# A change to a kernel

A Trainium2 kernel in raw Bass. Each change is traced through the code before it is run; then its result is given, and at the end why.

## The inputs

From the reference program:

~~~python
D_MODEL = 1024
BATCH = 1
SEQ = 256
DEPTH = 1
GRID_W = 64
CTX_LEN = 256
N_MIXERS = 2
N_HEADS = 16
HEAD_DIM = D_MODEL // N_HEADS
NA_MAX_ROWS = 8
NA_COLS = 16
POOL_SIZES = (2, 4, 8, 16)
N_POOL_GROUPS = len(POOL_SIZES)
POOL_GROUP_DIM = D_MODEL // N_POOL_GROUPS
N_EXPERTS = 32
TOP_K = 4
D_EXPERT = D_MODEL
SWIGLU_LIMIT = 7.0
SWIGLU_ALPHA = 1.702
RMS_EPS = 1e-6
N_ATTN_LAYERS = (DEPTH + N_MIXERS - 1) // N_MIXERS
N_POOL_LAYERS = DEPTH // N_MIXERS
kernel_name = 'hybrid_natten_pool_moe_dit'
_drawn_inputs = setup_inputs
def setup_inputs(seed: int = 0) -> dict:
    key = jax.random.key(seed)
    ks = jax.random.split(key, 20)
    f32 = jnp.float32
    D = D_MODEL
    nrm = lambda k, shape, s: jax.random.normal(k, shape, f32) * s
    return {
        'x': nrm(ks[0], (BATCH, SEQ, D), 1.0),
        'c': nrm(ks[1], (BATCH, D), 1.0),
        'ctx': nrm(ks[2], (BATCH, CTX_LEN, D), 1.0),
        'c_ctx': nrm(ks[3], (D,), 1.0),
        'ada_w': nrm(ks[4], (DEPTH, D, 6 * D), 0.5 * D ** -0.5),
        'ada_b': nrm(ks[5], (DEPTH, 6 * D), 0.02),
        'norm_g': 1.0 + nrm(ks[6], (DEPTH, 4, D), 0.05),
        'na_w_qkv': nrm(ks[7], (N_ATTN_LAYERS, D, 3 * D), D ** -0.5),
        'na_w_o': nrm(ks[8], (N_ATTN_LAYERS, D, D), D ** -0.5),
        'na_rpb': nrm(ks[9], (N_ATTN_LAYERS, N_HEADS, 2 * NA_MAX_ROWS - 1, 2 * NA_COLS - 1), 0.1),
        'pool_w': nrm(ks[10], (N_POOL_LAYERS, N_POOL_GROUPS, POOL_GROUP_DIM, POOL_GROUP_DIM), POOL_GROUP_DIM ** -0.5),
        'pool_b': nrm(ks[11], (N_POOL_LAYERS, N_POOL_GROUPS, POOL_GROUP_DIM), 0.02),
        'pool_scale': 1.0 + nrm(ks[12], (N_POOL_LAYERS, D), 0.1),
        'moe_w_router': nrm(ks[13], (DEPTH, D, N_EXPERTS), D ** -0.5),
        'moe_b_router': nrm(ks[14], (DEPTH, N_EXPERTS), 0.01),
        'moe_w_up': nrm(ks[15], (DEPTH, N_EXPERTS, D, 2 * D_EXPERT), D ** -0.5),
        'moe_b_up': nrm(ks[16], (DEPTH, N_EXPERTS, 2 * D_EXPERT), 0.02),
        'moe_w_down': nrm(ks[17], (DEPTH, N_EXPERTS, D_EXPERT, D), D_EXPERT ** -0.5),
        'moe_b_down': nrm(ks[18], (DEPTH, N_EXPERTS, D), 0.02),
    }
def setup_inputs(seed=0):
    import zlib
    import numpy as np
    out = dict(_drawn_inputs(seed))
    spreads = {}
    factors = {'na_rpb': 4.332, 'moe_b_up': 8.0, 'moe_b_down': 8.0, 'moe_b_router': 2.778}
    for name, (base, spread) in spreads.items():
        noise = np.random.default_rng([zlib.crc32(name.encode()), seed]).standard_normal(out[name].shape)
        drawn = base * np.exp(spread * noise) if base else spread * noise
        out[name] = __import__('jax').numpy.asarray(drawn.astype(out[name].dtype))
    for name, factor in factors.items():
        out[name] = (out[name] * factor).astype(out[name].dtype)
    return out
~~~

## The kernel

This version passes the check below. Parts that the changes do not touch are left out, as marked.

~~~python
from contextlib import ExitStack
import concourse.bass as bass
import numpy as np
from concourse import mybir
from concourse.alu_op_type import AluOpType as ALU
F32 = mybir.dt.float32
F32R = mybir.dt.float32r
BF16 = mybir.dt.bfloat16
I32 = mybir.dt.int32
ACT = mybir.ActivationFunctionType
AX = mybir.AxisListType
P = 128
D = 1024
TOK = 256
CTX = 256
KC = D // P
HEADS, HD = 16, 64
GRID_W, ROWS, WIN = 64, 4, 16
RPB_ROWS, RPB_COLS = 15, 31
E, TOPK = 32, 4
SLOTS = 64
MAX_EXTRA = (TOK * TOPK) // SLOTS - 1
NCOL = E + MAX_EXTRA + 1
EPS = 1e-6
NEG = -1.0e30
NOT_A_LOGIT = -3.0e38
LIMIT, ALPHA = 7.0, 1.702
HALF = 512
RING = 12
ADA0, QK, VV, ADA1, ADA2, WO, EXP = 0, 8, 16, 20, 28, 36, 40
PER, UPS = 6, 4
BIAS_SLOTS, BIAS_ROWS = 10, 6
def build(nc, x, c, ctx_in, c_ctx, ada_w, ada_b, norm_g, w_qkv, w_o, rpb, w_router, b_router,
          w_up, b_up, w_down, b_down, out):
    with ExitStack() as st:
        def sb(name, shape, dt=F32):
            return st.enter_context(nc.sbuf_tensor(name, shape, dt))
        def also(name, shape):
            with nc.sbuf_tensor(name, shape, F32R) as tensor:
                return tensor
        def sem(name):
            return st.enter_context(nc.semaphore(name))
        pair = [st.enter_context(nc.psum_tensor(f"pair{i}", [P, 2, HALF], F32)) for i in range(4)]
        bank = [pair[i // 2][:, i % 2, :] for i in range(8)]
        ring_low = also("ring_low", [P, RING, 2048])
        ring = sb("ring", [P, RING, 2048])
        tokens = sb("tokens", [P, 4, D])
        bias = tokens[:, :, :].rearrange("p a d -> p (a d)")[:, 0:BIAS_SLOTS * BIAS_ROWS * GRID_W].rearrange(
            "p (b c) -> p b c", c=BIAS_ROWS * GRID_W)
        hT_low_mem = also("hT_low", [P, KC * 512])
        hT_low = hT_low_mem[:, :].rearrange("p (k t) -> p k t", k=KC)
        hT_mem = sb("hT_mem", [P, KC * 512])
        hT = hT_mem[:, :].rearrange("p (k t) -> p k t", k=KC)
        oT = hT_mem[:, 0:2048].rearrange("p (k t) -> p k t", k=KC)
        acc = hT_mem[:, 2048:4096].rearrange("p (t d) -> p t d", t=2)
        kT_mem = sb("kT_mem", [P, KC * 512])
        kT = kT_mem[:, :].rearrange("p (k t) -> p k t", k=KC)
        x1 = kT_mem[:, 0:2048].rearrange("p (t d) -> p t d", t=2)
        x1T = kT_mem[:, 2048:4096].rearrange("p (k t) -> p k t", k=KC)
        q_mem = sb("q_mem", [P, KC * TOK])
        qT = q_mem[:, :].rearrange("p (k t) -> p k t", k=KC)
        h2 = q_mem[:, :].rearrange("p (t d) -> p t d", t=2)
# ... lines 63 to 81 left out
        mod_high, mod = [], []
# ... lines 83 to 91 left out
        adab = sb("adab", [P, 3, HALF])
# ... lines 93 to 103 left out
        ident = sb("ident", [P, P])
        ones = sb("ones", [P, P])
        before = sb("before", [P, P])
        sel = sb("sel", [P, 2, P])
        pmod = sb("pmod", [P, 1])
# ... lines 109 to 124 left out
        rinv = sb("rinv", [P, 2, 2])
        wr = sb("wr", [P, KC, E])
        br = sb("br", [P, E])
        bup = tokens[0:E, 0:2, :].rearrange("p a d -> p (a d)")
        xe = hT_mem[:, 0:HALF]
        bup_parts = tokens[:, 2, :].bitcast(BF16)[0:3 * E, :]
        bup_part = hT_mem[0:E, 2048:3072].bitcast(BF16)
        bdown = tokens[0:E, 3, :]
        rank_e, gate_e2 = small[:, 6:8, :], small[:, 4:6, :]
        rT, blocks, first = mod[1][0:E, 0:TOK], mod[1][0:E, 256:260], mod[1][0:E, 260:261]
        owner, base, place, inside = (mod[1][0:E, a:a + NCOL] for a in (320, 384, 448, 512))
        owner3 = mod[1][0:3 * E, 576:576 + NCOL]
        bsel = mod[1][0:3 * E, 640:640 + SLOTS // 2].bitcast(BF16)
        gate_slot = sb("gate_slot", [P, 1])
        rank_col = sb("rank_col", [P, 2, NCOL])
        gate_col = sb("gate_col", [P, 2, NCOL])
        block_no = sb("block_no", [E, NCOL])
        whose_i = sb("whose_i", [1, NCOL], I32)
        ends_i = sb("ends_i", [1, E], I32)
        slot_in = [sem(f"slot_in{i}") for i in range(RING)]
        expert_in = [sem(f"expert_in{j}") for j in range(PER)]
        ring_free = sem("ring_free")
# ... lines 147 to 156 left out
        dve_step = sem("dve_step")
        adab_zero = sem("adab_zero")
        c_sig, c_silu, c_T, cond_ready = sem("c_sig"), sem("c_silu"), sem("c_T"), sem("cond_ready")
        rows_ready, bc_done = sem("rows_ready"), sem("bc_done")
# ... lines 161 to 164 left out
        bias_ready, bias_used = sem("bias_ready"), sem("bias_used")
        s_done, max_ready, exp_ready = sem("s_done"), sem("max_ready"), sem("exp_ready")
# ... lines 167 to 176 left out
        counts_done, blocks_ready, first_done = sem("counts_done"), sem("blocks_ready"), sem("first_done")
        owner_ready, rT_done, rT_ready, tables_done = sem("owner_ready"), sem("rT_done"), sem("rT_ready"), sem("tables_done")
        tables_ready, rank_ready, bsel_ready, bup_split = sem("tables_ready"), sem("rank_ready"), sem("bsel_ready"), sem("bup_split")
# ... lines 180 to 183 left out
        sig_ready, pre_ready, act_ready = sem("sig_ready"), sem("pre_ready"), sem("act_ready")
        aT_low, aT_high, aT_dve, aT_act = sem("aT_low"), sem("aT_high"), sem("aT_dve"), sem("aT_act")
        y_ready, y_split, slot_gates = sem("y_ready"), sem("y_split"), sem("slot_gates")
        part_done, acc_done = sem("part_done"), sem("acc_done")
        gated, fin_ready = sem("gated"), sem("fin_ready")
        def chunk_here(eng, n):
            eng.wait_ge(slot_in[n % RING], 16 * (n // RING + 1))
        def expert_chunk_here(eng, e, j):
            eng.wait_ge(expert_in[j], e * 16 + 16)
        def expert_chunk(j):
            s = (EXP + 2 * j) % RING
            return ring[:, s:s + 2, :].rearrange("p s n -> p (s n)")
        def proj_here(eng, i):
            if i % 8 == 7:
                eng.wait_ge(split_used, i + 1)
            else:
                eng.wait_ge(proj_done, i + 1 - i // 8)
        def step_columns(s):
            what, k = s // KC, s % KC
            if what < 2:
                return (QK + k) % RING, slice(D * what, D * what + D)
            return (VV + k // 2) % RING, slice(D * (k % 2), D * (k % 2) + D)
        def token_rows(src):
            return src[0].rearrange("(t p) d -> p t d", p=P)
        def by_row(t):
            return t.rearrange("p (r c) -> p r c", c=GRID_W)
        def backwards(t):
            return by_row(t)[:, :, ::-1]
        def wchunk(n):
            return ring[:, n % RING, :]
        def wpair(n, i):
            return ring[:, (n + i // 2) % RING, D * (i % 2):D * (i % 2) + D]
        def load_bias(eng, h):
            s = h % BIAS_SLOTS
            for half in range(2):
# ... lines 219 to 221 left out
                eng.dma_start(dst.rearrange("p (i c) -> p i c", i=BIAS_ROWS), src).then_inc(in_bias[s], 16)
        def number_of_blocks(eng):
            eng.wait_ge(tables_ready, 1)
            return eng.value_load(ends_i[0:1, E - 1:E], min_val=E, max_val=E + MAX_EXTRA)
        LAST_BANKS = ((6, 7), (0, 1))
        TR_BANK = [2 + i % 6 for i in range(8)]
        BC1 = [(0, 0), (0, 1), (0, 2), (0, 3)]
        DUOS = HEADS
        MASK_AT = [5 + i for i in range(HEADS - BIAS_SLOTS)]
        BC_AT = [1, 3, 5, 7]
# ... lines 232 to 234 left out
        def _(sp):
# ... lines 236 to 274 left out
                load(n)
            up_2k = w_up[0].rearrange("e (j p k) n -> e j p (k n)", p=P, k=2)
            down_4k = w_down[0].rearrange("e (j p k) n -> e j p (k n)", p=P, k=4)
            def load_expert(e, j):
                src = (up_2k[bass.ds(e, 1), j] if j < UPS else down_4k[bass.ds(e, 1), j - UPS])
                sp.dma_start(expert_chunk(j), src.rearrange("a p n -> (a p) n")).then_inc(expert_in[j], 16)
            def expert(e, blocks_before):
                for j in range(PER):
                    sp.wait_ge(ring_free, blocks_before * PER + (EXP - PER + j + 1))
                    load_expert(e, j)
            for j in range(PER):
                sp.wait_ge(ring_free, EXP - RING + 2 * j + 2)
                load_expert(0, j)
            sp.wait_ge(tables_ready, 1)
            with sp.Fori(1, E) as e:
                blocks_before = sp.value_load(ends_i[0:1, bass.ds(e - 1, 1)], min_val=1, max_val=E + MAX_EXTRA)
                expert(e, blocks_before)
            for t in range(2):
                for i in range(2):
                    h = slice(HALF * i, HALF * i + HALF)
# ... lines 295 to 382 left out
        def _(sc):
# ... lines 384 to 464 left out
            def take_part_logit(t):
                sc.wait_ge(part_logit_done, t + 1)
                s.activation(part_logit[:, t, :], bank[4 + 2 * t][:, 0:P], ACT.Copy).then_inc(part_logit_ready, 1)
            sc.wait_ge(s_done, DUOS)
            sc.dma_start(x1, token_rows(x)).then_inc(in_res, 16)
            sc.wait_ge(bias_used, DUOS)
            sc.dma_start(bup, b_up[0]).then_inc(in_bup, 16)
            sc.dma_start(bdown, b_down[0]).then_inc(in_bdown, 16)
            for t in range(2):
                if t == 1:
# ... lines 475 to 497 left out
            def take_xT(b):
                sc.wait_ge(xeT_done, b + 1)
                s.activation(xT, bank[3][:, :].rearrange("p (j s) -> p j s", j=4), ACT.Copy).then_inc(xT_ready, 1)
# ... lines 501 to 506 left out
            def block_step(b, is_first=False):
                sc.wait_ge(combT_done, b + 1)
                if not is_first:
                    sc.wait_ge(combT_ready, b)
                    sc.wait_ge(y_split, b)
                s.activation(comb_gates, bank[4][:, 0:TOK], ACT.Copy, accum_out=gate_slot[:, :]).then_inc(slot_gates, 1)
                sc.wait_ge(glu_ready, b + 1)
                s.activation(sig, glu, ACT.Sigmoid, scale=ALPHA).then_inc(sig_ready, 1)
                take_xe(b + 1)
                sc.wait_ge(aT_high, b + 1)
                s.activation(aT[:, 2:4, :], bank[4][:, 0:TOK].rearrange("p (j s) -> p j s", j=2),
                             ACT.Copy).then_inc(aT_act, 1)
                take_xT(b + 1)
                sc.wait_ge(ring_free, b * PER + (EXP + PER))
                sc.wait_ge(slot_gates, b + 1)
                if not is_first:
                    sc.wait_ge(part_done, b * 4 + 4)
                s.activation(y_high, bank[2][:, :], ACT.Copy, scale=gate_slot[:, 0:1]).then_inc(y_ready, 1)
# ... lines 525 to 534 left out
        def _(ve):
            d = nc.vector
            steps = [0]
            def step(ins):
                ins.then_inc(dve_step, 1)
                steps[0] += 1
                ve.wait_ge(dve_step, steps[0])
# ... lines 542 to 546 left out
            ve.wait_ge(consts, 9)
            d.tensor_scalar(sel[:, 0, :], ones[:, :], 1.0, pmod[:, 0:1], ALU.subtract, ALU.is_equal)
            step(d.tensor_scalar(sel[:, 1, :], ones[:, :], pmod[:, 0:1], None, ALU.is_equal))
            def mean_squares(k, src, cols):
                d.tensor_scalar(ms[:, k, 0:cols], src, 1.0 / D, EPS, ALU.mult, ALU.add).then_inc(ms_ready, 1)
            for part in range(2):
                ve.wait_ge(ssq_ready, 2 * part + 2)
# ... lines 554 to 683 left out
            for i in range(2):
                ve.wait_ge(bc_done, 4 + i + 1)
                h = slice(HALF * i, HALF * i + HALF)
                d.scalar_tensor_tensor(scale2[:, h], bank[i][:, :], 1.0, gain[:, h], ALU.add, ALU.mult).then_inc(bc_dve, 1)
            ve.wait_ge(in_bup, 16)
            step(d.tensor_copy(bup_parts[0:E, :], bup))
            step(d.tensor_tensor(bup, bup, bup_parts[0:E, :], ALU.subtract))
            step(d.tensor_copy(bup_part, bup))
            step(d.tensor_tensor(bup, bup, bup_part, ALU.subtract))
# ... lines 693 to 744 left out
            def make_comb(ranks, gates, b):
                for t in range(2):
                    ins = d.tensor_scalar(comb[:, t, :, :], slot_no[:, :, :], ranks[:, t, bass.ds(b, 1)],
                                          gates[:, t, bass.ds(b, 1)], ALU.is_equal, ALU.mult)
                ins.then_inc(comb_ready, 1)
            def make_bsel(b):
                d.tensor_copy(bsel, owner3[:, bass.ds(b, 1)].to_broadcast([3 * E, SLOTS])).then_inc(bsel_ready, 1)
# ... lines 752 to 758 left out
                d.tensor_scalar(gate_e2[:, t, :], gate_e[:, t, :], top[:, t, 11:12], None, ALU.mult).then_inc(gates_ready, 1)
            ve.wait_ge(gates_ready, 2)
            ve.wait_ge(counts_done, 1)
            step(d.tensor_copy(blocks[:, 3:4], bank[6][0:E, 0:1]))
            step(d.tensor_scalar(blocks[:, 0:1], blocks[:, 3:4], float(SLOTS), 1.0, ALU.is_gt, ALU.add))
            step(d.tensor_scalar(blocks[:, 1:2], blocks[:, 3:4], float(2 * SLOTS), blocks[:, 0:1], ALU.is_gt, ALU.add))
            d.tensor_scalar(blocks[:, 2:3], blocks[:, 3:4], float(3 * SLOTS), blocks[:, 1:2], ALU.is_gt, ALU.add).then_inc(blocks_ready, 1)
            make_comb(rank_e, gate_e2, 0)
            ve.wait_ge(first_done, 1)
            ve.wait_ge(blocks_ready, 1)
            step(d.tensor_copy(first, bank[6][0:E, 0:1]))
            step(d.tensor_scalar(place, block_no[:, :], first, None, ALU.subtract))
            step(d.tensor_scalar(inside, place, blocks[:, 2:3], None, ALU.is_lt))
            step(d.scalar_tensor_tensor(owner, place, 0.0, inside, ALU.is_ge, ALU.mult))
            d.scalar_tensor_tensor(base, place, -float(SLOTS), owner, ALU.mult, ALU.mult).then_inc(owner_ready, 1)
            for i in range(3):
                ins = d.tensor_copy(owner3[E * i:E * i + E, :], owner)
            step(ins)
            make_bsel(0)
            ve.wait_ge(tables_done, 1)
            d.tensor_copy(whose_i[:, :], bank[6][0:1, 64:64 + NCOL])
            d.tensor_copy(ends_i[:, :], bank[6][0:1, 128:128 + E])
            d.tensor_copy(rank_col[:, :, :], bank[5][:, 0:2 * NCOL].rearrange("p (t b) -> p t b", t=2))
            ins = d.tensor_copy(gate_col[:, :, :], bank[5][:, 2 * NCOL:4 * NCOL].rearrange("p (t b) -> p t b", t=2))
            ins.then_inc(tables_ready, 1)
# ... lines 784 to 792 left out
            def block_step(b, is_first=False):
                ve.wait_ge(gather_done, b + 1)
                make_pick(rank_col, b + 1)
                if not is_first:
                    ve.wait_ge(acc_done, b * 4)
                add_part(0, b, is_first)
                add_part(1, b, is_first)
                ve.wait_ge(slot_gates, b + 1)
                d.tensor_scalar(combT, comb_gates.rearrange("p (t s) -> p t s", t=2), 0.0, None, ALU.is_gt).then_inc(combT_ready, 1)
                ve.wait_ge(glu_done, b + 1)
                d.tensor_scalar(glu, bank[0][:, :], LIMIT, None, ALU.min).then_inc(glu_ready, 1)
                ve.wait_ge(glu_ready, b + 1)
                ve.wait_ge(sig_ready, b + 1)
                d.tensor_tensor(glu, glu, sig, ALU.mult).then_inc(pre_ready, 1)
                ve.wait_ge(ring_free, b * PER + (EXP + UPS))
                d.tensor_scalar(lin, bank[1][:, :], LIMIT, -LIMIT, ALU.min, ALU.max).then_inc(lin_ready, 1)
                ve.wait_ge(pre_ready, b + 1)
                ve.wait_ge(lin_ready, b + 1)
                d.scalar_tensor_tensor(act, lin, 1.0, glu, ALU.add, ALU.mult).then_inc(act_ready, 1)
                ve.wait_ge(aT_low, b + 1)
                d.tensor_copy(aT[:, 0:2, :], bank[5][:, 0:TOK].rearrange("p (j s) -> p j s", j=2)).then_inc(aT_dve, 1)
                make_bsel(b + 1)
                make_comb(rank_col, gate_col, b + 1)
                ve.wait_ge(y_ready, b + 1)
                d.scalar_tensor_tensor(y_low, bank[2][:, :], gate_slot[:, 0:1], y_high, ALU.mult, ALU.subtract).then_inc(y_split, 1)
# ... lines 818 to 844 left out
        def _(pe):
# ... lines 846 to 852 left out
            def idle_products(dst, count):
                for _ in range(count):
                    mm(dst[:, 0:P], ident[:, :], ident[:, :], start=True, stop=True)
# ... lines 856 to 1019 left out
            mm(bank[0][:, E:2 * E], before[:, :], mask[:, 1, :], start=False, stop=True).then_inc(rank_done, 1)
            idle_products(bank[4], 3)
            pe.wait_ge(h2_ready, 2)
            def gather(b):
                pe.wait_ge(pick_ready, b + 1)
                for t in range(2):
                    for n in range(2):
                        last = mm(bank[3][64 * n:64 * n + 64, :], pick[:, t, :], h2[:, t, HALF * n:HALF * n + HALF],
                                  start=t == 0, stop=t == 1)
                last.then_inc(gather_done, 1)
            def transpose_xe(b):
                pe.wait_ge(xe_ready, b + 1)
                for j in range(4):
                    c0 = 2 * P * (j // 2) + j % 2
                    last = tr(bank[3][:, P * j:P * j + P], xe[:, c0:c0 + 2 * P - 1:2], ident[:, :])
                last.then_inc(xeT_done, 1)
# ... lines 1036 to 1046 left out
            for t in range(2):
                last = tr(bank[7][0:E, P * t:P * t + P], rank_e[:, t, :], ident[:, :])
            last.then_inc(rT_done, 1)
            pe.wait_ge(blocks_ready, 1)
            mm(bank[6][0:E, 0:1], before[0:E, 0:E], blocks[:, 2:3], start=True, stop=True).then_inc(first_done, 1)
            def make_tables():
                pe.wait_ge(owner_ready, 1)
                pe.wait_ge(rT_ready, 1)
                mm(bank[6][0:1, 64:64 + NCOL], pmod[0:E, 0:1], owner, start=True, stop=True)
                mm(bank[6][0:1, 128:128 + E], blocks[:, 2:3], before[0:E, 0:E], start=True, stop=False)
                mm(bank[6][0:1, 128:128 + E], blocks[:, 2:3], ident[0:E, 0:E], start=False, stop=True)
                for t in range(2):
                    mm(bank[5][:, NCOL * t:NCOL * t + NCOL], rT[:, P * t:P * t + P], owner, start=True, stop=False)
                    mm(bank[5][:, NCOL * t:NCOL * t + NCOL], ones[0:E, :], base, start=False, stop=True)
                for t in range(2):
                    last = mm(bank[5][:, NCOL * (2 + t):NCOL * (3 + t)], gT[:, P * t:P * t + P], owner, start=True, stop=True)
                last.then_inc(tables_done, 1)
            def start_sums(t):
                pe.wait_ge(in_bdown, 16)
                if t == 0:
                    pe.wait_ge(tables_ready, 1)
                else:
                    pe.wait_ge(acc_done, 2)
                for n in range(2):
                    mm(bank[6 + n][:, :], gT[:, P * t:P * t + P], bdown[:, HALF * n:HALF * n + HALF],
                       start=True, stop=True).then_inc(part_done, 1)
            def combine(t, b, banks=(6, 7)):
                if banks == (6, 7):
                    pe.wait_ge(acc_done, b * 4 + 2 * t)
                for n in range(2):
                    mm(bank[banks[n]][:, :], combT[64 * n:64 * n + 64, t, :], y_high[64 * n:64 * n + 64, :],
                       start=True, stop=False)
                for n in range(2):
                    mm(bank[banks[n]][:, :], combT[64 * n:64 * n + 64, t, :], y_low[64 * n:64 * n + 64, :],
                       start=False, stop=True).then_inc(part_done, 1)
            def block_step(b, e, is_first=False):
                def up(half, k):
                    w = expert_chunk(k // 2)[:, 2 * D * (k % 2):2 * D * (k % 2) + 2 * D]
                    for n in range(2):
                        c0 = D * half + HALF * n
                        last = mm(bank[half][64 * n:64 * n + 64, :], xT[:, k % 4, 64 * (k // 4):64 * (k // 4) + 64],
                                  w[:, c0:c0 + HALF], start=is_first and k == 0, stop=k == KC - 1)
                    return last
                def add_bias(half):
                    for n in range(2):
                        c0 = D * half + HALF * n
                        mm(bank[half][64 * n:64 * n + 64, :], bsel, bup_parts[:, c0:c0 + HALF],
                           start=not is_first, stop=False)
                def up_chunk(j):
                    expert_chunk_here(pe, e, j)
                    for k in (2 * j, 2 * j + 1):
                        up(0, k)
                        last = up(1, k)
                    last.then_inc(ring_free, 1)
                if not is_first:
                    pe.wait_ge(bsel_ready, b + 1)
                    add_bias(0)
                    add_bias(1)
                pe.wait_ge(xT_ready, b + 1)
                up_chunk(0)
                if is_first:
                    make_tables()
                else:
                    pe.wait_ge(y_split, b)
                    pe.wait_ge(combT_ready, b)
                    combine(0, b)
                up_chunk(1)
                if is_first:
                    start_sums(0)
                else:
                    combine(1, b)
                up_chunk(2)
                if is_first:
                    start_sums(1)
                    pe.wait_ge(bsel_ready, 1)
                    add_bias(0)
                    add_bias(1)
                pe.wait_ge(comb_ready, b + 1)
                for t in range(2):
                    last = tr(bank[4][:, P * t:P * t + P], comb[:, t, :, :].rearrange("p a s -> p (a s)"), ident[:, :])
                last.then_inc(combT_done, 1)
                expert_chunk_here(pe, e, UPS - 1)
                up(0, KC - 2)
                up(0, KC - 1).then_inc(glu_done, 1)
                up(1, KC - 2)
                up(1, KC - 1).then_inc(ring_free, 1)
                gather(b + 1)
                pe.wait_ge(act_ready, b + 1)
                for j in range(2):
                    last = tr(bank[5][:, P * j:P * j + P], act[:, j:HALF:4], ident[:, :])
# ... lines 1137 to 1144 left out
                for k in range(KC):
                    half, j = k // 4, k % 4
                    if j == 0:
                        expert_chunk_here(pe, e, UPS + half)
                    w = expert_chunk(UPS + half)[:, D * j:D * j + D]
                    for n in range(2):
                        last = mm(bank[2][64 * n:64 * n + 64, :], aT[:, j, 64 * half:64 * half + 64],
                                  w[:, HALF * n:HALF * n + HALF], start=k == 0, stop=k == KC - 1)
                    if j == 3:
                        last.then_inc(ring_free, 1)
            pe.wait_ge(bup_split, 1)
            block_step(0, 0, is_first=True)
            last_block = number_of_blocks(pe)
            with pe.Fori(1, last_block) as b:
                e = pe.value_load(whose_i[0:1, bass.ds(b, 1)], min_val=0, max_val=E - 1)
                block_step(b, e)
            pe.wait_ge(y_split, last_block)
            pe.wait_ge(combT_ready, last_block)
            combine(0, last_block, LAST_BANKS[0])
            combine(1, last_block, LAST_BANKS[1])
_INS = ["x", "c", "ctx", "c_ctx", "ada_w", "ada_b", "norm_g", "na_w_qkv", "na_w_o", "na_rpb", "moe_w_router",
        "moe_b_router", "moe_w_up", "moe_b_up", "moe_w_down", "moe_b_down"]
def kernel(**inputs):
    import concourse.bacc as bacc
    from concourse.bass_utils import run_bass_kernel_spmd
    nc = bacc.Bacc("TRN2", target_bir_lowering=False, num_devices=1)
    arrays, args = {}, []
    for name in _INS:
        a = np.ascontiguousarray(inputs[name])
        arrays[f"in_{name}"] = a
        args.append(nc.dram_tensor(f"in_{name}", a.shape, mybir.dt.from_np(a.dtype), kind="ExternalInput").ap())
    args.append(nc.dram_tensor("out_x", (1, TOK, D), F32, kind="ExternalOutput").ap())
# ... lines 1177 to 1180 left out
~~~

## The check

Each version is built for the chip and then run in the instruction-level simulator with its race detector on. The run must end, and the outputs must be finite and agree with the reference within bounds. A version can fail by a data race, a semaphore race, a deadlock, NaN or inf, wrong values, a read of memory that it has not written, or a refusal by the build. The simulator fills memory that was never written with NaN and refuses most reads of bytes that still belong to an earlier tile. The race detector takes semaphore waits and drains, with what follows from them, as order. Queue order serves between TensorE's matmuls and transposes, except in the row-tile case below; on another engine it does not order a compute instruction's write after an earlier compute instruction's read, whatever the distance. It also counts as data races, when nothing orders them, two engines on one PSUM bank and 32-partition quadrant, reads included; two matmuls from different row tiles of one tiling mode into one bank and quadrant; and two Pool instructions in which different Q7 cores both read or both write the same 16 partitions, the cores being counted from each operand's start partition. A wait on an engine's compute instruction covers its earlier compute instructions. Most reads of SBUF or PSUM bytes last written under another tensor's name are refused, padding included.

## Change 1, to the kernel above

~~~diff
--- before.py
+++ after.py
@@ -20,7 +20,12 @@
 E, TOPK = 32, 4
 SLOTS = 64
 MAX_EXTRA = (TOK * TOPK) // SLOTS - 1
-NCOL = E + MAX_EXTRA + 1
+TWICE = (6, 14, 22)
+SECOND = E - 1
+FIXED_PLACES = E - 1
+PLACE_OF = [p for p in range(FIXED_PLACES) for _ in range(2 if p in TWICE else 1)] + [FIXED_PLACES]
+FIXED = len(PLACE_OF) - 1
+NCOL = FIXED + 1 + MAX_EXTRA + 1
 EPS = 1e-6
 NEG = -1.0e30
 NOT_A_LOGIT = -3.0e38
@@ -29,6 +34,7 @@
 RING = 12
 ADA0, QK, VV, ADA1, ADA2, WO, EXP = 0, 8, 16, 20, 28, 36, 40
 PER, UPS = 6, 4
+BUFS = 8
 BIAS_SLOTS, BIAS_ROWS = 10, 6
 def build(nc, x, c, ctx_in, c_ctx, ada_w, ada_b, norm_g, w_qkv, w_o, rpb, w_router, b_router,
           w_up, b_up, w_down, b_down, out):
@@ -44,7 +50,9 @@
         bank = [pair[i // 2][:, i % 2, :] for i in range(8)]
         ring_low = also("ring_low", [P, RING, 2048])
         ring = sb("ring", [P, RING, 2048])
+        kT_mem = sb("kT_mem", [P, KC * 512])
         tokens = sb("tokens", [P, 4, D])
+        extra = sb("extra", [P, 3 * D])
         bias = tokens[:, :, :].rearrange("p a d -> p (a d)")[:, 0:BIAS_SLOTS * BIAS_ROWS * GRID_W].rearrange(
             "p (b c) -> p b c", c=BIAS_ROWS * GRID_W)
         hT_low_mem = also("hT_low", [P, KC * 512])
@@ -53,10 +61,9 @@
         hT = hT_mem[:, :].rearrange("p (k t) -> p k t", k=KC)
         oT = hT_mem[:, 0:2048].rearrange("p (k t) -> p k t", k=KC)
         acc = hT_mem[:, 2048:4096].rearrange("p (t d) -> p t d", t=2)
-        kT_mem = sb("kT_mem", [P, KC * 512])
         kT = kT_mem[:, :].rearrange("p (k t) -> p k t", k=KC)
-        x1 = kT_mem[:, 0:2048].rearrange("p (t d) -> p t d", t=2)
-        x1T = kT_mem[:, 2048:4096].rearrange("p (k t) -> p k t", k=KC)
+        x1 = extra[:, 0:2048].rearrange("p (t d) -> p t d", t=2)
+        x1T = hT_mem[:, 2048:4096].rearrange("p (k t) -> p k t", k=KC)
         q_mem = sb("q_mem", [P, KC * TOK])
         qT = q_mem[:, :].rearrange("p (k t) -> p k t", k=KC)
         h2 = q_mem[:, :].rearrange("p (t d) -> p t d", t=2)
@@ -125,13 +132,16 @@
         rinv = sb("rinv", [P, 2, 2])
         wr = sb("wr", [P, KC, E])
         br = sb("br", [P, E])
-        bup = tokens[0:E, 0:2, :].rearrange("p a d -> p (a d)")
+        bup = q_mem[0:E, :]
         xe = hT_mem[:, 0:HALF]
-        bup_parts = tokens[:, 2, :].bitcast(BF16)[0:3 * E, :]
+        bup_parts = adab[:, 0:2, :].rearrange("p g n -> p (g n)").bitcast(BF16)[0:3 * E, :]
         bup_part = hT_mem[0:E, 2048:3072].bitcast(BF16)
-        bdown = tokens[0:E, 3, :]
+        bdown = extra[0:E, 2048:3072]
         rank_e, gate_e2 = small[:, 6:8, :], small[:, 4:6, :]
         rT, blocks, first = mod[1][0:E, 0:TOK], mod[1][0:E, 256:260], mod[1][0:E, 260:261]
+        heavy, my_turn, twice, over, done = (mod[1][0:E, a:a + 1] for a in range(264, 269))
+        light_turn, heavy_lead, chosen_turn, upto, extra_blocks = (mod[1][0:E, a:a + 1] for a in range(272, 277))
+        owner_fixed, owner_over, base_over, base_fixed = (mod[1][0:E, a:a + NCOL] for a in (704, 768, 832, 896))
         owner, base, place, inside = (mod[1][0:E, a:a + NCOL] for a in (320, 384, 448, 512))
         owner3 = mod[1][0:3 * E, 576:576 + NCOL]
         bsel = mod[1][0:3 * E, 640:640 + SLOTS // 2].bitcast(BF16)
@@ -140,7 +150,10 @@
         gate_col = sb("gate_col", [P, 2, NCOL])
         block_no = sb("block_no", [E, NCOL])
         whose_i = sb("whose_i", [1, NCOL], I32)
-        ends_i = sb("ends_i", [1, E], I32)
+        total_i = sb("total_i", [1, 1], I32)
+        turn = sb("turn", [E, NCOL])
+        turn_rank = sb("turn_rank", [E, NCOL])
+        middle, last_one, number = sb("middle", [E, 1]), sb("last_one", [E, 1]), sb("number", [E, 1])
         slot_in = [sem(f"slot_in{i}") for i in range(RING)]
         expert_in = [sem(f"expert_in{j}") for j in range(PER)]
         ring_free = sem("ring_free")
@@ -184,15 +197,23 @@
         sig_ready, pre_ready, act_ready = sem("sig_ready"), sem("pre_ready"), sem("act_ready")
         aT_low, aT_high, aT_dve, aT_act = sem("aT_low"), sem("aT_high"), sem("aT_dve"), sem("aT_act")
         y_ready, y_split, slot_gates = sem("y_ready"), sem("y_split"), sem("slot_gates")
+        lin_done, y_done = sem("lin_done"), sem("y_done")
+        heavy_ready, heavy_counted, over_ready = sem("heavy_ready"), sem("heavy_counted"), sem("over_ready")
         part_done, acc_done = sem("part_done"), sem("acc_done")
         gated, fin_ready = sem("gated"), sem("fin_ready")
         def chunk_here(eng, n):
             eng.wait_ge(slot_in[n % RING], 16 * (n // RING + 1))
-        def expert_chunk_here(eng, e, j):
-            eng.wait_ge(expert_in[j], e * 16 + 16)
-        def expert_chunk(j):
-            s = (EXP + 2 * j) % RING
-            return ring[:, s:s + 2, :].rearrange("p s n -> p (s n)")
+        def expert_chunk_here(eng, p, j):
+            eng.wait_ge(expert_in[j], p * 16 + 16)
+        def slot_of(n):
+            return (n + 8) % RING
+        def expert_chunk(p, j):
+            i = (PER * p + j) % BUFS
+            if i == 0:
+                return kT_mem[:, :]
+            if i == 1:
+                return tokens[:, :, :].rearrange("p a d -> p (a d)")
+            return ring[:, 2 * i - 4:2 * i - 2, :].rearrange("p s n -> p (s n)")
         def proj_here(eng, i):
             if i % 8 == 7:
                 eng.wait_ge(split_used, i + 1)
@@ -201,8 +222,8 @@
         def step_columns(s):
             what, k = s // KC, s % KC
             if what < 2:
-                return (QK + k) % RING, slice(D * what, D * what + D)
-            return (VV + k // 2) % RING, slice(D * (k % 2), D * (k % 2) + D)
+                return slot_of(QK + k), slice(D * what, D * what + D)
+            return slot_of(VV + k // 2), slice(D * (k % 2), D * (k % 2) + D)
         def token_rows(src):
             return src[0].rearrange("(t p) d -> p t d", p=P)
         def by_row(t):
@@ -210,9 +231,9 @@
         def backwards(t):
             return by_row(t)[:, :, ::-1]
         def wchunk(n):
-            return ring[:, n % RING, :]
+            return ring[:, slot_of(n), :]
         def wpair(n, i):
-            return ring[:, (n + i // 2) % RING, D * (i % 2):D * (i % 2) + D]
+            return ring[:, slot_of(n + i // 2), D * (i % 2):D * (i % 2) + D]
         def load_bias(eng, h):
             s = h % BIAS_SLOTS
             for half in range(2):
@@ -222,7 +243,7 @@
                 eng.dma_start(dst.rearrange("p (i c) -> p i c", i=BIAS_ROWS), src).then_inc(in_bias[s], 16)
         def number_of_blocks(eng):
             eng.wait_ge(tables_ready, 1)
-            return eng.value_load(ends_i[0:1, E - 1:E], min_val=E, max_val=E + MAX_EXTRA)
+            return eng.value_load(total_i[0:1, 0:1], min_val=FIXED + 1, max_val=FIXED + 1 + MAX_EXTRA)
         LAST_BANKS = ((6, 7), (0, 1))
         TR_BANK = [2 + i % 6 for i in range(8)]
         BC1 = [(0, 0), (0, 1), (0, 2), (0, 3)]
@@ -275,20 +296,36 @@
                 load(n)
             up_2k = w_up[0].rearrange("e (j p k) n -> e j p (k n)", p=P, k=2)
             down_4k = w_down[0].rearrange("e (j p k) n -> e j p (k n)", p=P, k=4)
-            def load_expert(e, j):
+            def load_chunk(e, j, p):
                 src = (up_2k[bass.ds(e, 1), j] if j < UPS else down_4k[bass.ds(e, 1), j - UPS])
-                sp.dma_start(expert_chunk(j), src.rearrange("a p n -> (a p) n")).then_inc(expert_in[j], 16)
-            def expert(e, blocks_before):
+                sp.dma_start(expert_chunk(p, j), src.rearrange("a p n -> (a p) n")).then_inc(expert_in[j], 16)
+            def load_expert(e, p, chunks=range(PER)):
+                for j in chunks:
+                    sp.wait_ge(ring_free, EXP + PER * p + j - BUFS + 1)
+                    sp.wait_ge(expert_in[j], 16 * p)
+                    load_chunk(e, j, p)
+            for j in range(2, PER):
+                sp.wait_ge(ring_free, ADA2 + 2 * (j - 2) + 2)
+                load_chunk(0, j, 0)
+            sp.wait_ge(s_done, DUOS)
+            load_chunk(0, 0, 0)
+            sp.wait_ge(bias_used, DUOS)
+            load_chunk(0, 1, 0)
+            for j in range(2):
+                sp.wait_ge(ring_free, WO + 2 * j + 2)
+                sp.wait_ge(expert_in[j], 16)
+                load_chunk(SECOND, j, 1)
+            load_expert(SECOND, 1, range(2, PER))
+            sp.wait_ge(tables_ready, 1)
+            for p in range(2, FIXED_PLACES):
+                b = PLACE_OF.index(p)
+                load_expert(sp.value_load(whose_i[0:1, b:b + 1], min_val=0, max_val=E - 1), p)
+            last_block = number_of_blocks(sp)
+            with sp.Fori(FIXED, last_block) as b:
+                e = sp.value_load(whose_i[0:1, bass.ds(b, 1)], min_val=0, max_val=E - 1)
                 for j in range(PER):
-                    sp.wait_ge(ring_free, blocks_before * PER + (EXP - PER + j + 1))
-                    load_expert(e, j)
-            for j in range(PER):
-                sp.wait_ge(ring_free, EXP - RING + 2 * j + 2)
-                load_expert(0, j)
-            sp.wait_ge(tables_ready, 1)
-            with sp.Fori(1, E) as e:
-                blocks_before = sp.value_load(ends_i[0:1, bass.ds(e - 1, 1)], min_val=1, max_val=E + MAX_EXTRA)
-                expert(e, blocks_before)
+                    sp.wait_ge(ring_free, b * PER + (EXP + PER * (FIXED_PLACES - FIXED - 1) + j + 1))
+                    load_chunk(e, j, FIXED_PLACES)
             for t in range(2):
                 for i in range(2):
                     h = slice(HALF * i, HALF * i + HALF)
@@ -467,7 +504,6 @@
                 s.activation(part_logit[:, t, :], bank[4 + 2 * t][:, 0:P], ACT.Copy).then_inc(part_logit_ready, 1)
             sc.wait_ge(s_done, DUOS)
             sc.dma_start(x1, token_rows(x)).then_inc(in_res, 16)
-            sc.wait_ge(bias_used, DUOS)
             sc.dma_start(bup, b_up[0]).then_inc(in_bup, 16)
             sc.dma_start(bdown, b_down[0]).then_inc(in_bdown, 16)
             for t in range(2):
@@ -517,7 +553,7 @@
                 s.activation(aT[:, 2:4, :], bank[4][:, 0:TOK].rearrange("p (j s) -> p j s", j=2),
                              ACT.Copy).then_inc(aT_act, 1)
                 take_xT(b + 1)
-                sc.wait_ge(ring_free, b * PER + (EXP + PER))
+                sc.wait_ge(y_done, b + 1)
                 sc.wait_ge(slot_gates, b + 1)
                 if not is_first:
                     sc.wait_ge(part_done, b * 4 + 4)
@@ -547,6 +583,31 @@
             ve.wait_ge(consts, 9)
             d.tensor_scalar(sel[:, 0, :], ones[:, :], 1.0, pmod[:, 0:1], ALU.subtract, ALU.is_equal)
             step(d.tensor_scalar(sel[:, 1, :], ones[:, :], pmod[:, 0:1], None, ALU.is_equal))
+            def make_turns():
+                d.memset(turn[:, FIXED + 1:NCOL], -1.0)
+                d.memset(turn_rank[:, :], 0.0)
+                lights = [p for p in range(2, E) if p not in TWICE]
+                turns = {0: 0, 1: 1} | {p: 2 + i for i, p in enumerate(TWICE)} | {
+                    p: 2 + len(TWICE) + i for i, p in enumerate(lights)}
+                b = 0
+                while b <= FIXED:
+                    end = b + 1
+                    if PLACE_OF[b] in TWICE:
+                        end = b + 2
+                        d.memset(turn[:, b:end], float(turns[PLACE_OF[b]]))
+                    else:
+                        while end <= FIXED and turns[PLACE_OF[end]] - end == turns[PLACE_OF[b]] - b:
+                            end += 1
+                        d.tensor_scalar(turn[:, b:end], block_no[:, b:end], float(turns[PLACE_OF[b]] - b), None, ALU.add)
+                    b = end
+                d.tensor_scalar(number[:, :], pmod[0:E, :], 1.0, None, ALU.add)
+                d.tensor_scalar(last_one[:, :], pmod[0:E, :], float(SECOND), None, ALU.is_equal)
+                step(d.tensor_scalar(middle[:, :], pmod[0:E, :], float(SECOND), None, ALU.is_lt))
+                for p in TWICE:
+                    b = PLACE_OF.index(p) + 1
+                    d.memset(turn_rank[:, b:b + 1], -float(SLOTS))
+                step(d.scalar_tensor_tensor(middle[:, :], pmod[0:E, :], 0.0, middle[:, :], ALU.is_gt, ALU.mult))
+            make_turns()
             def mean_squares(k, src, cols):
                 d.tensor_scalar(ms[:, k, 0:cols], src, 1.0 / D, EPS, ALU.mult, ALU.add).then_inc(ms_ready, 1)
             for part in range(2):
@@ -686,6 +747,7 @@
                 h = slice(HALF * i, HALF * i + HALF)
                 d.scalar_tensor_tensor(scale2[:, h], bank[i][:, :], 1.0, gain[:, h], ALU.add, ALU.mult).then_inc(bc_dve, 1)
             ve.wait_ge(in_bup, 16)
+            ve.wait_ge(bc_done, 8)
             step(d.tensor_copy(bup_parts[0:E, :], bup))
             step(d.tensor_tensor(bup, bup, bup_parts[0:E, :], ALU.subtract))
             step(d.tensor_copy(bup_part, bup))
@@ -760,24 +822,45 @@
             ve.wait_ge(gates_ready, 2)
             ve.wait_ge(counts_done, 1)
             step(d.tensor_copy(blocks[:, 3:4], bank[6][0:E, 0:1]))
+            d.tensor_scalar(heavy, blocks[:, 3:4], float(SLOTS), middle[:, 0:1], ALU.is_gt, ALU.mult).then_inc(heavy_ready, 1)
             step(d.tensor_scalar(blocks[:, 0:1], blocks[:, 3:4], float(SLOTS), 1.0, ALU.is_gt, ALU.add))
             step(d.tensor_scalar(blocks[:, 1:2], blocks[:, 3:4], float(2 * SLOTS), blocks[:, 0:1], ALU.is_gt, ALU.add))
-            d.tensor_scalar(blocks[:, 2:3], blocks[:, 3:4], float(3 * SLOTS), blocks[:, 1:2], ALU.is_gt, ALU.add).then_inc(blocks_ready, 1)
+            step(d.tensor_scalar(blocks[:, 2:3], blocks[:, 3:4], float(3 * SLOTS), blocks[:, 1:2], ALU.is_gt, ALU.add))
             make_comb(rank_e, gate_e2, 0)
+            for i in range(3):
+                ins = d.tensor_scalar(owner3[E * i:E * i + E, 0:1], pmod[E * i:E * i + E, 0:1], 0.0, None, ALU.is_equal)
+            step(ins)
+            make_bsel(0)
+            ve.wait_ge(heavy_counted, 1)
+            heavies_before, heavies = bank[6][0:E, 8:9], bank[6][0:E, 9:10]
+            step(d.tensor_scalar(light_turn, heavies, number[:, 0:1], None, ALU.add))
+            step(d.tensor_tensor(light_turn, light_turn, heavies_before, ALU.subtract))
+            step(d.scalar_tensor_tensor(heavy_lead, heavies_before, 2.0, light_turn, ALU.add, ALU.subtract))
+            step(d.scalar_tensor_tensor(chosen_turn, heavy_lead, heavy, light_turn, ALU.mult, ALU.add))
+            step(d.tensor_scalar(my_turn, chosen_turn, middle[:, 0:1], last_one[:, 0:1], ALU.mult, ALU.add))
+            step(d.tensor_scalar(upto, my_turn, float(1 + len(TWICE)), None, ALU.is_le))
+            step(d.scalar_tensor_tensor(twice, my_turn, 2.0, upto, ALU.is_ge, ALU.mult))
+            step(d.scalar_tensor_tensor(extra_blocks, blocks[:, 2:3], -1.0, twice, ALU.add, ALU.subtract))
+            d.tensor_scalar(over, extra_blocks, 0.0, None, ALU.max).then_inc(over_ready, 1)
+            d.tensor_scalar(done, twice, 1.0, None, ALU.add)
+            step(d.tensor_scalar(owner_fixed, turn[:, :], my_turn, None, ALU.is_equal))
+            step(d.tensor_tensor(base_fixed, owner_fixed, turn_rank[:, :], ALU.mult))
             ve.wait_ge(first_done, 1)
-            ve.wait_ge(blocks_ready, 1)
-            step(d.tensor_copy(first, bank[6][0:E, 0:1]))
-            step(d.tensor_scalar(place, block_no[:, :], first, None, ALU.subtract))
-            step(d.tensor_scalar(inside, place, blocks[:, 2:3], None, ALU.is_lt))
-            step(d.scalar_tensor_tensor(owner, place, 0.0, inside, ALU.is_ge, ALU.mult))
-            d.scalar_tensor_tensor(base, place, -float(SLOTS), owner, ALU.mult, ALU.mult).then_inc(owner_ready, 1)
-            for i in range(3):
+            ve.wait_ge(over_ready, 1)
+            step(d.tensor_copy(first, bank[6][0:E, 10:11]))
+            step(d.tensor_scalar(place, block_no[:, :], -float(FIXED + 1), first, ALU.add, ALU.subtract))
+            step(d.tensor_scalar(inside, place, over, None, ALU.is_lt))
+            step(d.scalar_tensor_tensor(owner_over, place, 0.0, inside, ALU.is_ge, ALU.mult))
+            step(d.scalar_tensor_tensor(base_over, place, done, owner_over, ALU.add, ALU.mult))
+            d.tensor_tensor(owner, owner_fixed, owner_over, ALU.add)
+            step(d.scalar_tensor_tensor(base, base_over, -float(SLOTS), base_fixed, ALU.mult, ALU.add))
+            d.tensor_copy(owner3[0:E, :], owner).then_inc(owner_ready, 1)
+            for i in range(1, 3):
                 ins = d.tensor_copy(owner3[E * i:E * i + E, :], owner)
             step(ins)
-            make_bsel(0)
             ve.wait_ge(tables_done, 1)
             d.tensor_copy(whose_i[:, :], bank[6][0:1, 64:64 + NCOL])
-            d.tensor_copy(ends_i[:, :], bank[6][0:1, 128:128 + E])
+            d.tensor_scalar(total_i[:, :], bank[6][0:1, 128:129], float(FIXED + 1), None, ALU.add)
             d.tensor_copy(rank_col[:, :, :], bank[5][:, 0:2 * NCOL].rearrange("p (t b) -> p t b", t=2))
             ins = d.tensor_copy(gate_col[:, :, :], bank[5][:, 2 * NCOL:4 * NCOL].rearrange("p (t b) -> p t b", t=2))
             ins.then_inc(tables_ready, 1)
@@ -804,7 +887,7 @@
                 ve.wait_ge(glu_ready, b + 1)
                 ve.wait_ge(sig_ready, b + 1)
                 d.tensor_tensor(glu, glu, sig, ALU.mult).then_inc(pre_ready, 1)
-                ve.wait_ge(ring_free, b * PER + (EXP + UPS))
+                ve.wait_ge(lin_done, b + 1)
                 d.tensor_scalar(lin, bank[1][:, :], LIMIT, -LIMIT, ALU.min, ALU.max).then_inc(lin_ready, 1)
                 ve.wait_ge(pre_ready, b + 1)
                 ve.wait_ge(lin_ready, b + 1)
@@ -1020,12 +1103,14 @@
             mm(bank[0][:, E:2 * E], before[:, :], mask[:, 1, :], start=False, stop=True).then_inc(rank_done, 1)
             idle_products(bank[4], 3)
             pe.wait_ge(h2_ready, 2)
-            def gather(b):
+            def gather(b, frees=False):
                 pe.wait_ge(pick_ready, b + 1)
                 for t in range(2):
                     for n in range(2):
                         last = mm(bank[3][64 * n:64 * n + 64, :], pick[:, t, :], h2[:, t, HALF * n:HALF * n + HALF],
                                   start=t == 0, stop=t == 1)
+                        if (t, n) == (0, 0) and frees:
+                            last.then_inc(ring_free, 1)
                 last.then_inc(gather_done, 1)
             def transpose_xe(b):
                 pe.wait_ge(xe_ready, b + 1)
@@ -1047,14 +1132,17 @@
             for t in range(2):
                 last = tr(bank[7][0:E, P * t:P * t + P], rank_e[:, t, :], ident[:, :])
             last.then_inc(rT_done, 1)
-            pe.wait_ge(blocks_ready, 1)
-            mm(bank[6][0:E, 0:1], before[0:E, 0:E], blocks[:, 2:3], start=True, stop=True).then_inc(first_done, 1)
+            pe.wait_ge(heavy_ready, 1)
+            mm(bank[6][0:E, 8:9], before[0:E, 0:E], heavy, start=True, stop=True)
+            mm(bank[6][0:E, 9:10], ones[0:E, 0:E], heavy, start=True, stop=True).then_inc(heavy_counted, 1)
+            def count_extra():
+                pe.wait_ge(over_ready, 1)
+                mm(bank[6][0:E, 10:11], before[0:E, 0:E], over, start=True, stop=True).then_inc(first_done, 1)
             def make_tables():
                 pe.wait_ge(owner_ready, 1)
                 pe.wait_ge(rT_ready, 1)
                 mm(bank[6][0:1, 64:64 + NCOL], pmod[0:E, 0:1], owner, start=True, stop=True)
-                mm(bank[6][0:1, 128:128 + E], blocks[:, 2:3], before[0:E, 0:E], start=True, stop=False)
-                mm(bank[6][0:1, 128:128 + E], blocks[:, 2:3], ident[0:E, 0:E], start=False, stop=True)
+                mm(bank[6][0:1, 128:129], over, ones[0:E, 0:1], start=True, stop=True)
                 for t in range(2):
                     mm(bank[5][:, NCOL * t:NCOL * t + NCOL], rT[:, P * t:P * t + P], owner, start=True, stop=False)
                     mm(bank[5][:, NCOL * t:NCOL * t + NCOL], ones[0:E, :], base, start=False, stop=True)
@@ -1079,9 +1167,9 @@
                 for n in range(2):
                     mm(bank[banks[n]][:, :], combT[64 * n:64 * n + 64, t, :], y_low[64 * n:64 * n + 64, :],
                        start=False, stop=True).then_inc(part_done, 1)
-            def block_step(b, e, is_first=False):
+            def block_step(b, p, is_first=False, is_again=False, is_last=True):
                 def up(half, k):
-                    w = expert_chunk(k // 2)[:, 2 * D * (k % 2):2 * D * (k % 2) + 2 * D]
+                    w = expert_chunk(p, k // 2)[:, 2 * D * (k % 2):2 * D * (k % 2) + 2 * D]
                     for n in range(2):
                         c0 = D * half + HALF * n
                         last = mm(bank[half][64 * n:64 * n + 64, :], xT[:, k % 4, 64 * (k // 4):64 * (k // 4) + 64],
@@ -1090,14 +1178,21 @@
                 def add_bias(half):
                     for n in range(2):
                         c0 = D * half + HALF * n
-                        mm(bank[half][64 * n:64 * n + 64, :], bsel, bup_parts[:, c0:c0 + HALF],
-                           start=not is_first, stop=False)
+                        ins = mm(bank[half][64 * n:64 * n + 64, :], bsel, bup_parts[:, c0:c0 + HALF],
+                                 start=not is_first, stop=False)
+                        if (half, n) == (0, 0) and not (is_first or is_again):
+                            ins.then_inc(ring_free, 1)
+                def chunk_arrived(j):
+                    if not is_again:
+                        expert_chunk_here(pe, place_no, j)
                 def up_chunk(j):
-                    expert_chunk_here(pe, e, j)
+                    chunk_arrived(j)
                     for k in (2 * j, 2 * j + 1):
                         up(0, k)
                         last = up(1, k)
-                    last.then_inc(ring_free, 1)
+                    if is_last:
+                        last.then_inc(ring_free, 1)
+                place_no = p if is_fixed(b) else b + (FIXED_PLACES - FIXED)
                 if not is_first:
                     pe.wait_ge(bsel_ready, b + 1)
                     add_bias(0)
@@ -1105,18 +1200,19 @@
                 pe.wait_ge(xT_ready, b + 1)
                 up_chunk(0)
                 if is_first:
-                    make_tables()
+                    count_extra()
                 else:
                     pe.wait_ge(y_split, b)
                     pe.wait_ge(combT_ready, b)
                     combine(0, b)
                 up_chunk(1)
                 if is_first:
-                    start_sums(0)
+                    make_tables()
                 else:
                     combine(1, b)
                 up_chunk(2)
                 if is_first:
+                    start_sums(0)
                     start_sums(1)
                     pe.wait_ge(bsel_ready, 1)
                     add_bias(0)
@@ -1125,12 +1221,12 @@
                 for t in range(2):
                     last = tr(bank[4][:, P * t:P * t + P], comb[:, t, :, :].rearrange("p a s -> p (a s)"), ident[:, :])
                 last.then_inc(combT_done, 1)
-                expert_chunk_here(pe, e, UPS - 1)
+                chunk_arrived(UPS - 1)
                 up(0, KC - 2)
                 up(0, KC - 1).then_inc(glu_done, 1)
                 up(1, KC - 2)
-                up(1, KC - 1).then_inc(ring_free, 1)
-                gather(b + 1)
+                up(1, KC - 1).then_inc(lin_done, 1)
+                gather(b + 1, frees=is_last)
                 pe.wait_ge(act_ready, b + 1)
                 for j in range(2):
                     last = tr(bank[5][:, P * j:P * j + P], act[:, j:HALF:4], ident[:, :])
@@ -1145,19 +1241,23 @@
                 for k in range(KC):
                     half, j = k // 4, k % 4
                     if j == 0:
-                        expert_chunk_here(pe, e, UPS + half)
-                    w = expert_chunk(UPS + half)[:, D * j:D * j + D]
+                        chunk_arrived(UPS + half)
+                    w = expert_chunk(p, UPS + half)[:, D * j:D * j + D]
                     for n in range(2):
                         last = mm(bank[2][64 * n:64 * n + 64, :], aT[:, j, 64 * half:64 * half + 64],
                                   w[:, HALF * n:HALF * n + HALF], start=k == 0, stop=k == KC - 1)
-                    if j == 3:
+                    if k == 3 and is_last:
                         last.then_inc(ring_free, 1)
+                last.then_inc(y_done, 1)
+            def is_fixed(b):
+                return isinstance(b, int)
             pe.wait_ge(bup_split, 1)
-            block_step(0, 0, is_first=True)
+            for b in range(FIXED):
+                p = PLACE_OF[b]
+                block_step(b, p, is_first=b == 0, is_again=b > 0 and PLACE_OF[b - 1] == p, is_last=PLACE_OF[b + 1] != p)
             last_block = number_of_blocks(pe)
-            with pe.Fori(1, last_block) as b:
-                e = pe.value_load(whose_i[0:1, bass.ds(b, 1)], min_val=0, max_val=E - 1)
-                block_step(b, e)
+            with pe.Fori(FIXED, last_block) as b:
+                block_step(b, FIXED_PLACES)
             pe.wait_ge(y_split, last_block)
             pe.wait_ge(combT_ready, last_block)
             combine(0, last_block, LAST_BANKS[0])
@@ -1167,7 +1267,7 @@
 def kernel(**inputs):
     import concourse.bacc as bacc
     from concourse.bass_utils import run_bass_kernel_spmd
-    nc = bacc.Bacc("TRN2", target_bir_lowering=False, num_devices=1)
+    nc = bacc.Bacc("TRN2", target_bir_lowering=False, num_devices=1, dynamic_dma_scratch_size=4096)
     arrays, args = {}, []
     for name in _INS:
         a = np.ascontiguousarray(inputs[name])
~~~

### Trace

1. Hunks, in order.
   - Constants: `TWICE`, `PLACE_OF`, `FIXED`, `NCOL`, `BUFS`.
   - `kT_mem` is allocated earlier and `extra` is new. `x1` and `bdown` go to `extra`, `x1T` to `hT_mem`, `bup` to `q_mem`, `bup_parts` to `adab`.
   - New small slices in `mod[1]`, new `turn`, `turn_rank`, `middle`, `last_one`, `number`, and `total_i` for `ends_i`.
   - New semaphores `lin_done`, `y_done`, `heavy_*`, `over_ready`.
   - `expert_chunk(p, j)` rotates eight buffers, and `slot_of` shifts the ring slots.
   - SP: new expert loader. ACT: one wait removed, one replaced.
   - DVE: `make_turns`, a `bc_done` wait, new table arithmetic.
   - PE: new counts, moved `ring_free` increments, 34 unrolled blocks. Builder: scratch size 4096.

2. Constants. Places 0..30 with three doubled give 34 entries, plus place 31, so `FIXED` = 34 and `NCOL` = 34+1+15+1 = 51. `last_block` is 35..50, the largest b is 49, and b+1 = 50 is the last column. The `mod[1]` slices start 64 apart and are 51 wide. `owner3` is 576:627 and `bsel` starts at 640. Bank 6 columns 64:115 stay below 128, and bank 5 ends at 204. No overlap.

3. Space. `extra` adds 12288 bytes and the scratch argument asks for 4096. If 16 KiB was reserved before, 12288 bytes come back. The rest: `turn` and `turn_rank` 408, wider tables about 72, three scalars 12, minus 124, so about 368 bytes plus padding. The full total cannot be formed.

4. Does the shifted ring keep the old waits valid? `slot_of(28)` = 0, so ADA2 chunks 28..35 lie in slots 0..7 and WO in 8..11. Place 0, j=2..5 uses i=2..5, slots 0..7. Its wait for j=2 is 30, which frees 28 and 29. Place 1, j=0 uses slots 8,9 and waits 38; j=1 waits 40. These match. `load` and `split_weights` are partly left out.

5. kT and tokens as buffers. Chunk 0 is loaded after `s_done` 16, when every score has read `kT`; chunk 1 after `bias_used` 16. `x1`, `bup`, `bdown` and `bup_parts` have all left those bytes. The removed ACT `bias_used` wait guarded `tokens`, and `bup` now goes to `q_mem`, whose `qT` readers finish by `s_done`.

6. Fixed loads. Chunk n = 6p+j reuses the buffer of n-8 and waits `EXP + n - 8 + 1`. Place 1, j=2 (n=8, kT) waits 41. Block 0 gives 41, 42, 43 from `up_chunk`, 44 at the first gather matmul, 45 at k==3, and 46 at block 1's first `add_bias` matmul. Matmuls complete in program order, per the Trainium skill's TensorE page, so the later matmul covers the reads.

7. Doubled place 6 (b=6, 7). At b=6 `add_bias` frees place 5's chunk 5 and `is_last` is false, so nothing else is freed. At b=7 `is_again` suppresses that increment, and the up, gather and k==3 increments run. At b=8 chunk 5 is freed. Six per place.

8. Dynamic loads. At b=34 the wait is 204+40-24+j+1 = 221+j, which is chunk j of place 30. The buffers are i = 186%8+j = 2..7, whose former users n-8 were freed at 219+j. At b=35 the wait is 227+j, which is place 31's chunk j. Can j=5 deadlock at 226? Block 34's `add_bias` gives it, before any `chunk_arrived`. PE waits (b-3)*16+16, at b=34 512, which is 32 loads.

9. Can two loads in flight share `expert_in[j]`? The DMA page of the Trainium skill warns that later partial increments can fill an earlier count. Fixed loads wait `expert_in[j]` >= 16p first. Dynamic loads wait for a chunk of the same j to be freed, and PE had waited for its arrival. Closed.

10. Turn columns. Lights number 27, turns 5..31. b=2..5 have offset 3; b=6,7 turn 2; b=8 turn 9, offset 1; b=17 offset -1; b=26 and b=34 offset -3. Runs never cross a doubled place (at b=6 the difference is -4). Unused columns hold -1. The second memsets of `turn_rank` and the in-place `middle` follow a `step`.

11. Expert turns. Experts 0 and 31 get 0 and 1. A light one gets e+1+H-HB and a heavy one 2+HB, a permutation of 2..31. `twice` covers 2..4. `over` = max(blocks-1-twice, 0), at most 15 in all. Rank offset is -64 in the second fixed column and -64*(place+done) later. A doubled expert with few tokens yields a block of zero gates, finite.

12. Operands and DVE hazards. Every new DVE instruction takes at most one tensor from PSUM. `over` is awaited through `over_ready`, and `done` precedes two steps. `owner` and `base` are finished before `owner3[0:E]` raises `owner_ready`. `make_bsel(0)` reads column 0, set for pmod 0 in each 32 rows. That needs `pmod` to repeat every 32 partitions, and its definition is left out; use in `sel` fits it.

13. Bank 6. PE writes columns 8:10 after `heavy_ready`, which follows DVE's read of column 0. It writes column 10 after `over_ready`, which follows the reads of 8:10, and the tables after `owner_ready`, which follows the read of 10. `start_sums(0)` waits `tables_ready`. Starts clear bits, not data, so the earlier columns survive.

14. Is there a wait cycle in block 0? PE runs chunk 0, `count_extra`, chunk 1, `make_tables`. DVE needs `heavy_counted`, given before block 0, then `first_done`, then `tables_done`. SP waits 44 before `tables_ready`, and nothing in that chain needs SP's later loads. No cycle.

15. Aliases. `bup_part` and `x1T` share bytes. The bup split is stepped on DVE, apparently before `x1` is formed, while `take_x1T` is left out. `acc` comes after routing. `bup_parts` overwrites two groups of `adab` after `bc_done` 8. Steps 7 and 8 of that count come from `broadcast`, left out, and the printed waits before it ask only 6.

16. `make_turns` reads `block_no` after `consts` 9. Whether that count covers `block_no` is in left-out lines, so it remains open.

17. Replaced waits. `lin_done` is raised on the last `up(1, ...)` matmul and `y_done` on the k=7 matmul, once a block, doubled places included. ACT and DVE wait b+1. Consistent.

18. Nothing printed fails. The riskiest new access is the eight-buffer reuse with late frees, closed by `sp.wait_ge(ring_free, EXP + PER * p + j - BUFS + 1)` and the `expert_in` wait beside it. The open residue includes `block_no`, `adab`, `x1T` and `pmod` in unseen lines. The forecast is a pass.

Verdict before the run: it passes the check (chance of passing: 77 in 100).

### Result

The version passed the check. It also gave the right result on a Trainium2 chip.

## Why change 1 passed

A near version failed with a data race:

~~~text
PsumBankConflict: PSUM bank conflict (core 0): PE WRITE(pair3) and the earlier DVE READ(pair3) both use PSUM bank 6, partitions 0-31, and nothing orders them: the earlier instruction is DVE instruction #231 and engine PE is only synchronized with DVE instructions through #230.
Prior Instruction I-2716 : DVE TensorCopy out=[dt.float32@mod1_set+259:[[1024, 32], [1, 1]]] in=[dt.float32@pair3_set:[[1024, 32], [1, 1]]]  update:S[dve_step]++1
[cut]
~~~

From that version to this one:

~~~diff
--- before.py
+++ after.py
@@ -822,6 +822,6 @@
             ve.wait_ge(gates_ready, 2)
             ve.wait_ge(counts_done, 1)
-            d.tensor_scalar(heavy, bank[6][0:E, 0:1], float(SLOTS), middle[:, 0:1], ALU.is_gt, ALU.mult).then_inc(heavy_ready, 1)
             step(d.tensor_copy(blocks[:, 3:4], bank[6][0:E, 0:1]))
+            d.tensor_scalar(heavy, blocks[:, 3:4], float(SLOTS), middle[:, 0:1], ALU.is_gt, ALU.mult).then_inc(heavy_ready, 1)
             step(d.tensor_scalar(blocks[:, 0:1], blocks[:, 3:4], float(SLOTS), 1.0, ALU.is_gt, ALU.add))
             step(d.tensor_scalar(blocks[:, 1:2], blocks[:, 3:4], float(2 * SLOTS), blocks[:, 0:1], ALU.is_gt, ALU.add))
~~~

The easiest place to break was the new count in bank 6. After `pe.wait_ge(heavy_ready, 1)` TensorE writes `bank[6][0:E, 8:9]` and `bank[6][0:E, 9:10]`, while VectorE has just read `bank[6][0:E, 0:1]`. The columns differ, but the bank and partitions 0-31 are the same. The check's rule, and the PSUM page of the Trainium skill, go by bank and quadrant, not by column.

In the near version `heavy` read the bank itself and raised `heavy_ready`. The copy into `blocks[:, 3:4]` read the bank after it. The message fits: the copy (output `mod1_set+259`, that is 256 + 3) is DVE instruction #231, and PE is ordered only through #230. The cut message does not name the PE write; it is likely the first of the two count matmuls.

Here `step(d.tensor_copy(blocks[:, 3:4], bank[6][0:E, 0:1]))` comes first and VectorE waits for it to complete. `heavy` then reads `blocks[:, 3:4]` in SBUF. When `heavy_ready` rises, no read of bank 6 is pending. The later handovers hold in the same way: the reads of columns 8 and 9 are stepped before `over_ready`, and the read of column 10 before `owner_ready`. The passing kernel before the change was protected by `blocks_ready`, raised after the stepped copy.

The near version on a chip: not run.

The trace in hindsight. The forecast was right. Step 13 decided the bank 6 question: it puts the writes after `heavy_ready`, "which follows DVE's read of column 0". It did not quote the `step` around the copy or the SBUF source of `heavy`, which make that true, and step 18 ranked buffer reuse as riskier. The recount of steps 6 to 8 agrees: 41 to 46 for block 0, 221+j at b=34, and 512 for 32 loads.

Steps 4, 12, 15 and 16 leaned partly on left-out lines; step 15's "apparently" was a guess. The pass settles, for the simulator, the doubts on `adab`, `x1T`, `block_no`, `pmod` and the space. The chip run shows a right result, not an order for each of those accesses.

To carry over. When a semaphore that lets TensorE write a PSUM bank is raised by a VectorE instruction, list every VectorE read of that bank and quadrant, whatever the column. Check that each one has completed by the instruction that raises it, is covered by another wait that TensorE passes before the write, or is issued only after VectorE has waited for TensorE's write, as the reads of columns 8 and 9 wait for `heavy_counted`.
